# A change to a kernel

A Trainium2 kernel in raw Bass. Each change is traced through the code before it is run; then its result is given, and at the end why.

## The inputs

From the reference program:

~~~python
D_MODEL = 1024
BATCH = 1
SEQ = 256
DEPTH = 1
MEM_LEN = 256
ATT_HEADS = 8
ATT_HEAD_DIM = 64
ATT_WIDTH = ATT_HEADS * ATT_HEAD_DIM
MOBA_BLOCK = 256
MOBA_TOPK = 3
QUERY_CHUNK = 32
REL_BUCKETS = 32
REL_MAX_DIST = 128
CONV_WIDTH = D_MODEL // 2
CONV_K = 3
XATT_HEADS = 4
XATT_HEAD_DIM = 128
XATT_WIDTH = XATT_HEADS * XATT_HEAD_DIM
N_BRANCH = 3
N_EXPERTS = 32
TOP_K = 4
D_EXPERT = D_MODEL
SWIGLU_LIMIT = 7.0
SWIGLU_ALPHA = 1.702
ROUTE_BLOCK = 128
EPS = 1e-5
NEG = -1e30
IN_COLS = 3 * ATT_WIDTH + 3 * CONV_WIDTH + XATT_WIDTH + N_BRANCH * D_MODEL
kernel_name = "hybrid_moba_shortconv_xattn_moe"
_drawn_inputs = setup_inputs
def setup_inputs(seed: int = 0) -> dict:
    key = jax.random.key(seed)
    ks = jax.random.split(key, 24)
    f32 = jnp.float32
    L = DEPTH
    def nrm(k, shape, fan_in):
        return jax.random.normal(k, shape, f32) * (fan_in ** -0.5)
    def gain(k, shape):
        return 1.0 + 0.05 * jax.random.normal(k, shape, f32)
    return {
        "x": jax.random.normal(ks[0], (BATCH, SEQ, D_MODEL), f32),
        "mem": jax.random.normal(ks[1], (BATCH, MEM_LEN, D_MODEL), f32),
        "rel_bias": 0.3 * jax.random.normal(ks[2], (REL_BUCKETS, ATT_HEADS), f32),
        "norm_mix_g": gain(ks[3], (L, D_MODEL)),
        "w_in": nrm(ks[4], (L, D_MODEL, IN_COLS), D_MODEL),
        "b_gate": 0.1 * jax.random.normal(ks[5], (L, N_BRANCH, D_MODEL), f32),
        "conv_w": nrm(ks[6], (L, CONV_K, CONV_WIDTH), CONV_K),
        "norm_mem_g": gain(ks[7], (L, D_MODEL)),
        "w_mem_kv": nrm(ks[8], (L, D_MODEL, 2 * XATT_WIDTH), D_MODEL),
        "w_br_att": nrm(ks[9], (L, ATT_WIDTH, D_MODEL), ATT_WIDTH),
        "w_br_conv": nrm(ks[10], (L, CONV_WIDTH, D_MODEL), CONV_WIDTH),
        "w_br_xatt": nrm(ks[11], (L, XATT_WIDTH, D_MODEL), XATT_WIDTH),
        "w_out": nrm(ks[12], (L, D_MODEL, D_MODEL), D_MODEL),
        "norm_ffn_g": gain(ks[13], (L, D_MODEL)),
        "w_router": nrm(ks[14], (L, D_MODEL, N_EXPERTS), D_MODEL),
        "b_router": 0.01 * jax.random.normal(ks[15], (L, N_EXPERTS), f32),
        "w_gu": nrm(ks[16], (L, N_EXPERTS, D_MODEL, 2 * D_EXPERT), D_MODEL),
        "b_gu": 0.01 * jax.random.normal(ks[17], (L, N_EXPERTS, 2 * D_EXPERT), f32),
        "w_down": nrm(ks[18], (L, N_EXPERTS, D_EXPERT, D_MODEL), D_EXPERT),
        "b_down": 0.01 * jax.random.normal(ks[19], (L, N_EXPERTS, D_MODEL), f32),
        "norm_final_g": gain(ks[20], (D_MODEL,)),
    }
def setup_inputs(seed=0):
    import zlib
    import numpy as np
    out = dict(_drawn_inputs(seed))
    spreads = {}
    factors = {'norm_mem_g': 3.748, 'b_router': 3.136, 'b_gu': 8.0, 'b_down': 8.0}
    for name, (base, spread) in spreads.items():
        noise = np.random.default_rng([zlib.crc32(name.encode()), seed]).standard_normal(out[name].shape)
        drawn = base * np.exp(spread * noise) if base else spread * noise
        out[name] = __import__('jax').numpy.asarray(drawn.astype(out[name].dtype))
    for name, factor in factors.items():
        out[name] = (out[name] * factor).astype(out[name].dtype)
    return out
~~~

## The kernel

This version passes the check below. Parts that the changes do not touch are left out, as marked.

~~~python
import concourse.bass as bass
from concourse import mybir
import numpy as np
import math
from contextlib import ExitStack
P = 128
D = 1024
S = 256
M = 256
ATT_H, ATT_D = 8, 64
X_H, X_D = 4, 128
CONV = 512
E = 32
TOPK = 4
BUCKETS = 32
MAX_DIST = 128
EPS = 1e-5
NEG = -1e30
LIMIT = 7.0
ALPHA = 1.702
F = D
KC = D // P
TT = S // P
SLOTS = 64
PASSES = S // SLOTS
STEPS = PASSES * E
TOEP = 3 * P - 1
RING = 16
PIECE = 2048
DRING = 4
IN_ORDER = 4
QA, KA, VA, CB, CC, CU, QX, GL = 0, 512, 1024, 1536, 2048, 2560, 3072, 3584
PROJ = ([("w_mem_kv", 256 * j) for j in range(4)]
        + [("w_in", col + 256 * j) for col in (QA, KA, VA, CC, CU, QX, CB) for j in range(2)])
BRANCHES = [(1, "w_br_conv"), (0, "w_br_att"), (2, "w_br_xatt")]
GROUPS = [(b, w, half) for b, w in BRANCHES for half in range(2)]
N_PROJ = len(PROJ)
FIRST_HEAD = N_PROJ - ATT_H
N_MIX = N_PROJ + 3 * len(GROUPS) + 4
FIRST_CONV = PROJ.index(("w_in", CU))
HEADS = ATT_H + X_H
MIX_RING = 12
def merged_tile(n):
    return GROUPS[n // 2][2] * 4 + (n % 2) * 2
def mixer_slot(p):
    return (p + 8 - (N_MIX - MIX_RING)) % MIX_RING
def mixer_loads(p):
    return sum(mixer_slot(q) == mixer_slot(p) for q in range(p + 1))
def loads_before(slot):
    return sum(mixer_slot(q) == slot for q in range(N_MIX))
C_ID, C_TRI, C_SLOT, C_HALF, C_PICK = 0, P, 2 * P, 3 * P, 4 * P
C_KEPT = C_PICK + STEPS + 1
def shape_constants():
# ... lines 54 to 57 left out
    c[:, C_SLOT:C_SLOT + P] = np.tile(np.arange(SLOTS), 2)[None]
# ... lines 59 to 61 left out
    hot = np.zeros((BUCKETS + 1, TOEP), np.float32)
# ... lines 63 to 73 left out
def trunk_layer(nc, a, out, scratch):
    ctx = ExitStack()
    with ctx:
        build(nc, a, out, scratch, ctx)
def build(nc, a, out, scratch, ctx):
# ... lines 79 to 82 left out
    ALU = mybir.AluOpType
    ACT = mybir.ActivationFunctionType
    AX = mybir.AxisListType
    def sb(name, shape, dt=fp32):
        return nc.alloc_sbuf_tensor(name, shape, dt)
    at_of = {}
    def region(name, shape):
        tensor = sb(name, shape)
        at_of[name] = nc.sbuf_base - 4 * math.prod(shape[1:])
        return tensor
    def rounded(name, shape, where, at):
        return nc.alloc_sbuf_tensor_at(name, shape, fp32r, offset=at_of[where] + 4 * at)
    ring = region("ring", [P, RING, PIECE])
# ... lines 96 to 98 left out
    region_r = region("region_r", [P, 6152])
# ... lines 100 to 103 left out
    consts = sb("consts", [P, C_KEPT])
# ... lines 105 to 110 left out
    norm = sb("norm", [P, 4, 8])
    more_i32 = sb("more_i32", [1, 1], i32)
    best_u = sb("best_u", [P, TT, 8], u32)
    ident = consts[:, C_ID:C_ID + P]
    before = consts[:, C_TRI:C_TRI + P]
# ... lines 116 to 122 left out
    w_high = [rounded(f"w_high{n}", [P, PIECE], "ring", (13 + n) * PIECE) for n in range(3)]
    w_low = [rounded(f"w_low{n}", [P, PIECE], "ring", n * PIECE) for n in range(MIX_RING)]
# ... lines 125 to 127 left out
    memT = dring[:, 2, :].rearrange("p (c t) -> p c t", c=KC)
    memT_low = rounded("memT_low", [P, KC, M], "dring", 2 * PIECE)
    memT_high = rounded("memT_high", [P, KC, M], "dring", 3 * PIECE)
# ... lines 131 to 136 left out
    mem_nat = region_x[:, :].rearrange("p (t d) -> p t d", t=TT)
# ... lines 138 to 147 left out
    rstd_row = ring[:, 12, 0:256]
    rstd_diag = ring[:, 12, 256:512].rearrange("p (t m) -> p t m", t=TT)
    all_ones = ring[:, 12, 512:640]
    squares = ring[:, 15, :].rearrange("p (t d) -> p t d", t=TT)
# ... lines 152 to 162 left out
    table, hot = table_hot[:, 0:ATT_H], table_hot[:, ATT_H:]
    bias_of_dist = region_r[0:ATT_H, 5650:5650 + TOEP]
# ... lines 165 to 195 left out
    bank = [nc.alloc_psum_tensor(f"bank{n}", [P, 512], fp32) for n in range(8)]
    acc = [bank[0:2], bank[2:4]]
    gate_ps, lin_ps, tr_ps, y_ps = bank[4], bank[5], bank[6], bank[7]
    def sem(name):
        return ctx.enter_context(nc.semaphore(name))
    ident_in, consts_in = sem("ident_in"), sem("consts_in")
    w_high_half, w_low_half = sem("w_high_half"), sem("w_low_half")
    ones_ready, diag_ready, rstd_row_done, rstd_row_sb = sem("ones_ready"), sem("diag_ready"), sem("rstd_row_done"), sem("rstd_row_sb")
    x_in = [sem(f"x_in{t}") for t in range(TT)]
    mem_in = [sem(f"mem_in{t}") for t in range(TT)]
    table_in, flip_in, rows_in, bias_in, scratch_out = sem("table_in"), sem("flip_in"), sem("rows_in"), sem("bias_in"), sem("scratch_out")
    x_again_in, b_gu_in, b_down_in, router_in = sem("x_again_in"), sem("b_gu_in"), sem("b_down_in"), sem("router_in")
    final_gain_in, out_done, g_pairs_in = sem("final_gain_in"), sem("out_done"), sem("g_pairs_in")
    piece_in = [sem(f"piece_in{n}") for n in range(RING)]
    down_in = [sem(f"down_in{n}") for n in range(DRING)]
    pieces_used, downs_used = sem("pieces_used"), sem("downs_used")
    cols_done, dist_done, bias_flipped = sem("cols_done"), sem("dist_done"), sem("bias_flipped")
# ... lines 213 to 218 left out
    w_high_ready, w_low_ready = sem("w_high_ready"), sem("w_low_ready")
    gained, act_high, hT_parts = sem("gained"), sem("act_high"), sem("hT_parts")
# ... lines 221 to 223 left out
    cols_sb, dist_sb, mean_done, normed = sem("cols_sb"), sem("dist_sb"), sem("mean_done"), sem("normed")
# ... lines 225 to 235 left out
    sq_done, root_done, exp_done, probsT_sb = sem("sq_done"), sem("root_done"), sem("exp_done"), sem("probsT_sb")
# ... lines 237 to 240 left out
    def _(sp):
        def mixer_piece(p, src, chunks):
            if p >= MIX_RING:
                sp.wait_ge(pieces_used, p - MIX_RING + 1)
            q = mixer_slot(p)
            sp.dma_start(ring[:, q, :].rearrange("p (c n) -> p c n", c=chunks), src).then_inc(piece_in[q], 16)
        for t in range(TT):
            sp.dma_start(mem_nat[:, t, :], a["mem"][0, t * P:(t + 1) * P, :]).then_inc(mem_in[t], 16)
        p = 0
        for name, col in PROJ:
            if p == 1:
                for t in range(TT):
                    sp.dma_start(x_nat[:, t, :], a["x"][0, t * P:(t + 1) * P, :]).then_inc(x_in[t], 16)
                sp.dma_start(flip, a["consts"][:, C_KEPT:]).then_inc(flip_in, 16)
                sp.dma_start(consts[:, P:C_KEPT], a["consts"][:, P:C_KEPT]).then_inc(consts_in, 16)
            if p == 4:
                sp.wait_ge(bias_in, 16)
            mixer_piece(p, a[name][0, :, col:col + 256].rearrange("(c p) n -> p c n", p=P), KC)
            p += 1
        for b, name, half in GROUPS:
# ... lines 261 to 266 left out
        for j in range(4):
            mixer_piece(p, a["w_out"][0, j * 256:(j + 1) * 256, :].rearrange("(c p) n -> p c n", p=P), 2)
            p += 1
        sp.wait_ge(y_att_sb, ATT_H // 2 + X_H)
        sp.dma_start(x_again, a["x"][0].rearrange("(t p) d -> p t d", p=P)).then_inc(x_again_in, 16)
        def up_pair(expert, slot, m):
            sp.dma_start(ring[:, slot:slot + 2, :].rearrange("p k n -> p (k n)"),
                         a["w_gu"][0, bass.ds(expert, 1), m * 256:(m + 1) * 256, :]
                         .rearrange("e (p k) n -> p (e k n)", k=2)).then_inc(piece_in[slot], 16)
        def expert_up(expert, slot0, uses):
            for m in range(KC // 2):
                sp.wait_ge(pieces_used, uses + 2 * m + 1)
                up_pair(expert, slot0 + 2 * m, m)
        def down_piece(expert, j):
            sp.dma_start(dring[:, j, :], a["w_down"][0, bass.ds(expert, 1), j * 256:(j + 1) * 256, :]
                         .rearrange("e (p c) n -> p (e c n)", c=2)).then_inc(down_in[j], 16)
        def expert_down(expert, uses):
            for j in range(DRING):
                sp.wait_ge(downs_used, uses + j)
                down_piece(expert, j)
# ... lines 287 to 313 left out
        with sp.Fori(0, IN_ORDER) as i:
            for u in range(2):
                e = i * 2 + (e0 + u)
                expert_up(e, 8 * (1 - u), ups + e * KC)
                expert_down(e, downs + e * DRING)
        sp.wait_ge(pieces_used, more * (KC * E) + (KC * (E - 1) + N_MIX))
        sp.dma_start(b_down, a["b_down"][0]).then_inc(b_down_in, 16)
        sp.dma_start(gain_out, a["norm_final_g"].unsqueeze(0).broadcast_to([P, D])).then_inc(final_gain_in, 16)
        for t in range(TT):
            sp.wait_ge(fin_sb, t + 1)
            sp.dma_start(out[0, t * P:(t + 1) * P, :], x2[:, t, :]).then_inc(out_done, 16)
        sp.wait_ge(out_done, 16 * TT)
    @block.gpsimd
    def _(pool):
        pool.wait_ge(dist_sb, 1)
        pool.dma_start(scratch[:, 0:TOEP], bias_of_dist).then_inc(scratch_out, 16)
        pool.wait_ge(scratch_out, 16)
        pool.dma_start(bias, bass.AP(scratch.tensor, 0, [[1, P], [384, ATT_H], [1, 2 * P]])).then_inc(bias_in, 16)
        pool.wait_ge(conv_parts, 2)
        pool.dma_start(b_gu, a["b_gu"]).then_inc(b_gu_in, 16)
        pool.wait_ge(merged_sb, 2 * len(GROUPS))
        pool.dma_start(w_rt, a["w_router"][0].rearrange("(c p) e -> p c e", p=P)).then_inc(router_in, 16)
        pool.dma_start(b_rt, a["b_router"].broadcast_to([P, E])).then_inc(router_in, 16)
        pool.dma_start(g_pairs.rearrange("p (m k) -> p m k", k=2),
                       bass.AP(a["rows"].tensor, 16 * P, [[2, P], [256, 4], [1, 2]])).then_inc(g_pairs_in, 16)
    @block.scalar
    def _(act):
        act.dma_start(consts[:, 0:P], a["consts"][:, 0:P]).then_inc(ident_in, 16)
        act.dma_start(rows, a["rows"]).then_inc(rows_in, 16)
        act.dma_start(table_hot, a["table_hot"]).then_inc(table_in, 16)
        act.wait_ge(mean_done, 1)
        act.activation(norm[:, 0, 4:6], norm[:, 0, 2:4], ACT.Sqrt)
        def square_sums(src, into, n, t):
            act.activation(into[:, t, :], src[:, t, :], ACT.Square, accum_out=norm[:, n, t:t + 1]).then_inc(sq_done, 1)
        def root(n):
            act.wait_ge(mean_done, n + 2)
            act.activation(norm[:, n, 4:6], norm[:, n, 2:4], ACT.Sqrt).then_inc(root_done, 1)
        def w_high_part(p):
            if p >= N_MIX:
                return
            q = mixer_slot(p)
            act.wait_ge(piece_in[q], 16 * mixer_loads(p))
            if p >= 3:
                act.wait_ge(pieces_used, p - 2)
            act.activation(w_high[p % 3][:, :], ring[:, q, :], ACT.Copy).then_inc(w_high_ready, 1)
        def act_high_part(u, src, dst):
            act.wait_ge(gained, u + 1)
            t, half = u % 4 // 2, u % 2
            cut = (slice(None), slice(4 * half, 4 * half + 4), slice(t * P, (t + 1) * P))
            act.activation(dst[cut], src[cut], ACT.Copy).then_inc(act_high, 1)
        for u in range(4):
            act_high_part(u, memT, memT_high)
        act.wait_ge(piece_in[mixer_slot(0)], 16)
        for half, ready in enumerate((w_high_half, w_high_ready)):
            cut = slice(half * 1024, half * 1024 + 1024)
            act.activation(w_high[0][:, cut], ring[:, mixer_slot(0), cut], ACT.Copy).then_inc(ready, 1)
        for t in range(TT):
            act.wait_ge(mem_in[t], 16)
            square_sums(mem_nat, squares, 0, t)
        root(0)
        w_high_part(1)
        act.wait_ge(sq_done, TT)
        for t in range(TT):
            act.wait_ge(x_in[t], 16)
            square_sums(x_nat, squares, 1, t)
        act.wait_ge(sq_done, 2 * TT)
        root(1)
        w_high_part(2)
        act.wait_ge(x_rstd_ready, 1)
        for t in range(TT):
            act.activation(x_nat[:, t, :], x_nat[:, t, :], ACT.Copy, scale=norm[:, 1, 6 + t:7 + t]).then_inc(normed, 1)
        def exp(hh):
            act.wait_ge(top_ready, hh + 1)
            pr = probs[hh % 2]
# ... lines 388 to 399 left out
        def probsT_copy(hh):
            act.wait_ge(probsT_done, hh + 1)
            n = 384 if hh < ATT_H else 512
            act.activation(probsT[hh % 2][:, 0:n], bank[4][:, 0:n], ACT.Copy).then_inc(probsT_sb, 1)
        def pv_high(hh):
            if hh < ATT_H and hh % 2 == 0:
                return
            u, dst = ((hh // 2, y_att_high[:, hh // 2, :]) if hh < ATT_H else
                      (hh - ATT_H // 2, y_x_high[:, hh - ATT_H, :]))
            act.wait_ge(pv_done, u + 1)
            act.activation(dst, bank[5][:, 0:256], ACT.Copy).then_inc(y_att_high_ready, 1)
        def heads(j):
            if 0 <= j - 2 < HEADS:
                probsT_copy(j - 2)
            if 0 <= j - 3 < HEADS:
                pv_high(j - 3)
            if 0 <= j < HEADS:
                exp(j)
# ... lines 418 to 427 left out
        def sigmoid(n):
            b, _, half = GROUPS[n // 2]
            act.wait_ge(pieces_used, N_PROJ + 3 * (n // 2) + n % 2 + 1)
            if n >= 2:
                act.wait_ge(merged_sb, n - 1)
            for k in range(2):
                tile = b * 8 + half * 4 + (n % 2) * 2 + k
                last = act.activation(sig[n % 2][:, k * 256:k * 256 + 256], bank[n % 2][:, k * 256:k * 256 + 256],
                                      ACT.Sigmoid, bias=b_gate[:, tile:tile + 1])
            last.then_inc(gates_sb, 1)
        def merged_high_part(n):
            if n < 8:
                return
            tile = merged_tile(n)
            act.wait_ge(merged_sb, n + 1)
            act.activation(merged_high[:, tile:tile + 2, :], merged[:, tile:tile + 2, :], ACT.Copy)\
                .then_inc(merged_high_ready, 1)
# ... lines 445 to 458 left out
        for u in range(2):
            act.wait_ge(x2T_done, u + 1)
            act.activation(x2T[:, 4 * u:4 * u + 4, 0:P], bank[6 + u][:, :].rearrange("p (c t) -> p c t", c=4), ACT.Copy)\
                .then_inc(x2T_copied, 1)
        for t in range(TT):
            act.wait_ge(x2_sb, 2 * t + 2)
            act.wait_ge(sq_done, 2 * TT + t)
            square_sums(x2, squares2, 2, t)
        root(2)
        act.wait_ge(best_ready, 1)
        for t in range(TT):
            last = act.activation(elog[:, t, :], logit[:, t, :], ACT.Exp, bias=small[:, t:t + 1])
        last.then_inc(router_exp, 1)
        for t in range(TT):
            act.activation(h2[:, t, :].rearrange("p (m k q) -> p m k q", m=4, k=2),
                           x2[:, t, :].rearrange("p (m q k) -> p m k q", m=4, k=2),
                           ACT.Copy, scale=norm[:, 2, 6 + t:7 + t]).then_inc(h2_sb, 1)
        act.wait_ge(wexpT_done, 1)
        act.activation(wexpT, bank[7][0:E, 0:TT * P], ACT.Copy).then_inc(wexpT_sb, 1)
        act.wait_ge(passes_ready, 1)
        more = act.value_load(more_i32[0:1, 0:1], min_val=0, max_val=PASSES - 1)
        with act.Fori(0, more * (E // 2) + E // 2) as i:
            for u in range(2):
# ... lines 482 to 485 left out
                act.wait_ge(y_ready, s + 1)
                act.activation(unused, y_ps[:, 0:TT * P], ACT.Copy, accum_out=w_slot).then_inc(w_slot_ready, 1)
                act.wait_ge(hidT_done, s + 1)
                act.activation(hidT, gate_ps[:, :], ACT.Copy).then_inc(hidT_sb, 1)
# ... lines 490 to 495 left out
        for t in range(TT):
            act.wait_ge(acc_done, t + 1)
            for half in range(2):
                last = act.activation(h2[:, t, half * 512:half * 512 + 512], acc[t][half][:, :], ACT.Square,
                                      accum_out=norm[:, 3, 2 * t + half:2 * t + half + 1])
            last.then_inc(sq_done, 1)
            act.wait_ge(mean_done, 5 + t)
            act.activation(norm[:, 3, 6 + t:7 + t], norm[:, 3, 4 + t:5 + t], ACT.Sqrt).then_inc(root_done, 1)
    @block.vector
    def _(dve):
        steps = [0]
        def link(ins):
            steps[0] += 1
            ins.then_inc(dve_step, 1)
            dve.wait_ge(dve_step, steps[0])
        dve.memset(norm[:, 0, 2:4], 1.0).then_inc(mean_done, 1)
        dve.memset(counting[:, 1, :], 1.0)
        dve.memset(all_ones, 1.0).then_inc(ones_ready, 1)
        dve.memset(z[:, :, 0:2], 0.0)
        def rstd(n):
            dve.wait_ge(sq_done, TT * (n + 1))
            dve.tensor_scalar(norm[:, n, 2:4], norm[:, n, 0:2], 1.0 / D, EPS, ALU.mult, ALU.add).then_inc(mean_done, 1)
            dve.wait_ge(root_done, n + 1)
            ins = dve.reciprocal(norm[:, n, 6:8], norm[:, n, 4:6])
            if n == 1:
                ins.then_inc(x_rstd_ready, 1)
            else:
                link(ins)
        def with_gain(ps, gain, dst, half, t, done):
            g4 = gain[:, 4 * half:4 * half + 4].unsqueeze(2).broadcast_to([P, 4, P])
            dve.tensor_tensor(dst[:, 4 * half:4 * half + 4, t * P:(t + 1) * P],
                              ps[:, :].rearrange("p (c t) -> p c t", c=4), g4, ALU.mult).then_inc(done, 1)
        dve.wait_ge(cols_done, 1)
        dve.tensor_copy(cols[:, :], bank[2][:, 0:60]).then_inc(cols_sb, 1)
        def act_low_part(u, src, high, low):
            dve.wait_ge(act_high, u + 1)
            t, half = u % 4 // 2, u % 2
            cut = (slice(None), slice(4 * half, 4 * half + 4), slice(t * P, (t + 1) * P))
            dve.tensor_tensor(low[cut], src[cut], high[cut].bitcast(fp32), ALU.subtract).then_inc(hT_parts, 1)
        def w_low_part(p):
            if p >= N_MIX:
                return
            q = mixer_slot(p)
            dve.wait_ge(w_high_ready, p + 1)
            dve.tensor_tensor(w_low[q][:, :], ring[:, q, :], w_high[p % 3][:, :].bitcast(fp32), ALU.subtract)\
                .then_inc(w_low_ready, 1)
        dve.wait_ge(cols_sb, 1)
        for u in range(4):
            dve.wait_ge(hT_done, u + 1)
            with_gain(bank[4 + u], g_mem, memT, u % 2, u // 2, gained)
            if u:
                act_low_part(u - 1, memT, memT_high, memT_low)
        act_low_part(3, memT, memT_high, memT_low)
        for half, (high, low) in enumerate(((w_high_half, w_low_half), (w_high_ready, w_low_ready))):
            cut = slice(half * 1024, half * 1024 + 1024)
            dve.wait_ge(high, 1)
            dve.tensor_tensor(w_low[mixer_slot(0)][:, cut], ring[:, mixer_slot(0), cut], w_high[0][:, cut].bitcast(fp32),
                              ALU.subtract).then_inc(low, 1)
        dve.wait_ge(dist_done, 1)
        dve.tensor_copy(bias_of_dist, bank[3][0:ATT_H, 0:TOEP]).then_inc(dist_sb, 1)
        rstd(0)
        dve.wait_ge(ident_in, 16)
        for t in range(TT):
            dve.tensor_scalar(rstd_diag[:, t, :], ident, norm[:, 0, 6 + t:7 + t], None, ALU.mult).then_inc(diag_ready, 1)
        w_low_part(1)
        rstd(1)
        w_low_part(2)
        dve.wait_ge(rstd_row_done, 1)
        dve.tensor_copy(rstd_row, bank[2][:, 0:256]).then_inc(rstd_row_sb, 1)
        dve.wait_ge(rstd_row_sb, 1)
        def projection(u):
            dve.wait_ge(pieces_used, u + 1)
            ps = bank[u % 2][:, :].rearrange("p (k t) -> p k t", k=2)
            name, col = PROJ[u]
            if name == "w_mem_kv":
                j = col // 256
                if j < 2:
                    ins = dve.tensor_tensor(kx[:, 2 * j:2 * j + 2, :], ps,
                                            rstd_row.unsqueeze(1).broadcast_to([P, 2, S]), ALU.mult)
                else:
                    for t in range(TT):
                        ins = dve.tensor_scalar(vx[:, t, (j - 2) * 256:(j - 1) * 256], ps[:, t, :],
                                                norm[:, 0, 6 + t:7 + t], None, ALU.mult)
            elif col < VA:
                ins = dve.tensor_copy(qk[:, col // P:col // P + 2, :], ps)
            elif col < CB:
                ins = dve.tensor_copy(v_att[:, :, col - VA:col - VA + 256], ps)
            elif col >= QX:
                ins = dve.tensor_copy(qx[:, (col - QX) // P:(col - QX) // P + 2, :], ps)
            elif col >= CU:
                k = (col - CU) // P
                dve.wait_ge(proj_sb, u - 1)
                ins = dve.tensor_tensor(z[:, k:k + 2, 2:], ps, z[:, k:k + 2, 2:], ALU.mult)
            elif col >= CC:
                k = (col - CC) // P
                ins = dve.tensor_copy(z[:, k:k + 2, 2:], ps)
            else:
                k = (col - CB) // P
                ins = dve.tensor_tensor(y_conv[:, k:k + 2, :], ps, y_conv[:, k:k + 2, :], ALU.mult)
            ins.then_inc(proj_sb, 1)
            if name == "w_in" and col >= CU:
                dve.wait_ge(proj_sb, u + 1)
                c = u - FIRST_CONV
                link(dve.tensor_scalar(y_conv[:, c, :], z[:, c, 0:S], conv_w[:, c:c + 1], None, ALU.mult))
                for tap in (1, 2):
                    w = conv_w[:, 4 * tap + c:4 * tap + c + 1]
                    link(dve.scalar_tensor_tensor(y_conv[:, c, :], z[:, c, tap:tap + S], w, y_conv[:, c, :],
                                                  ALU.mult, ALU.add))
# ... lines 604 to 622 left out
        def head_norm(hh):
            dve.wait_ge(exp_done, hh + 1)
            link(dve.reciprocal(top[:, hh, :], sums[:, hh, :]))
            pr = probs[hh % 2]
            cuts = (slice(0, 256), slice(256, 384 if hh < ATT_H else 512))
            for n, cut in enumerate(cuts):
                last = dve.tensor_scalar(pr[:, cut], pr[:, cut], top[:, hh, n:n + 1], None, ALU.mult)
            last.then_inc(probs_ready, 1)
        def pv_low(hh):
            if hh < ATT_H and hh % 2 == 0:
                return
            u = hh // 2 if hh < ATT_H else hh - ATT_H // 2
            high, low, k = (y_att_high, y_att_low, hh // 2) if hh < ATT_H else (y_x_high, y_x_low, hh - ATT_H)
            dve.wait_ge(y_att_high_ready, u + 1)
            dve.tensor_tensor(low[:, k, :], bank[5][:, 0:256], high[:, k, :].bitcast(fp32), ALU.subtract)\
                .then_inc(y_att_sb, 1)
        def heads_before(j):
            if 0 <= j - 4 < HEADS:
                pv_low(j - 4)
            if 0 <= j - 1 < HEADS:
                head_norm(j - 1)
        def conv_low(k):
            dve.wait_ge(conv_high, k // 2 + 1)
            dve.tensor_tensor(y_conv_low[:, k:k + 2, :], y_conv[:, k:k + 2, :],
                              y_conv_high[:, k:k + 2, :].bitcast(fp32), ALU.subtract).then_inc(conv_parts, 1)
# ... lines 648 to 682 left out
        def merged_low_part(n):
            if n < 8:
                return
            tile = merged_tile(n)
            dve.wait_ge(merged_high_ready, n - 7)
            dve.tensor_tensor(merged_low[:, tile:tile + 2, :], merged[:, tile:tile + 2, :],
                              merged_high[:, tile:tile + 2, :].bitcast(fp32), ALU.subtract).then_inc(merged_parts, 1)
# ... lines 690 to 764 left out
        def gather_matrices(s):
            for t in range(TT):
                for k in range(2):
                    last = dve.tensor_scalar(gat[:, t, k * SLOTS:(k + 1) * SLOTS], slot_no[:, 0:SLOTS],
                                             place[:, t, bass.ds(s + k, 1)], None, ALU.is_equal)
            last.then_inc(gat_ready, 1)
        def gathered_half(ps, n, half):
            dve.tensor_tensor(xg[n][:, 4 * half:4 * half + 4, :], ps[:, :].rearrange("p (c s) -> p c s", c=4),
                              g_pairs[:, 4 * half:4 * half + 4].unsqueeze(2).broadcast_to([P, 4, 2 * SLOTS]), ALU.mult)\
                .then_inc(xg_sb, 1)
        def scatter_matrix(s):
            for t in range(TT):
                last = dve.tensor_scalar(sca[:, t, :], slot_no, place[:, t, bass.ds(s, 1)], wexp[:, t, bass.ds(s, 1)],
                                         ALU.is_equal, ALU.mult)
            last.then_inc(sca_ready, 1)
        def bias_selector(s):
            dve.tensor_scalar(sel[:, :], half_of, pick[:, bass.ds(s, 1)], None, ALU.mult).then_inc(sel_ready, 1)
# ... lines 782 to 799 left out
        last = dve.memset(place[:, :, STEPS:], -1.0)
# ... lines 801 to 810 left out
        with dve.Fori(0, more * (E // 4) + E // 4) as i:
            for u in range(4):
                s = i * 4 + u
                if u % 2 == 0:
                    dve.wait_ge(gathered, s + 2)
                    gather_matrices(s + 2)
                dve.wait_ge(pieces_used, (s + 1) * KC + N_MIX)
                dve.tensor_scalar(g_sb, gate_ps[:, :], LIMIT, None, ALU.min).then_inc(g_ready, 1)
                dve.tensor_scalar(hid, lin_ps[:, :], LIMIT, -LIMIT, ALU.min, ALU.max).then_inc(up_read, 1)
                dve.wait_ge(g_ready, s + 1)
                dve.wait_ge(up_read, s + 2)
                dve.scalar_tensor_tensor(hid, hid, 1.0, g_sb, ALU.add, ALU.mult).then_inc(hid_half, 1)
                dve.wait_ge(hid_half, s + 1)
                dve.wait_ge(sig_ready, s + 1)
                dve.tensor_tensor(hid_even_odd, hid_pairs, sg_pairs, ALU.mult).then_inc(hid_ready, 1)
                dve.wait_ge(w_slot_ready, s + 1)
                dve.tensor_scalar(scaT[u % 2][:, :, :].rearrange("p t s -> p (t s)"), y_ps[:, 0:TT * P], 0.0, None,
# ... lines 828 to 835 left out
                                         y_parts[0:64, 0:512].bitcast(fp32), ALU.mult, ALU.subtract)
                dve.scalar_tensor_tensor(y_parts[0:64, 512:1024], y_ps[64:128, :], w_slot[64:128, :],
                                         y_parts[64:128, 512:1024].bitcast(fp32), ALU.mult, ALU.subtract)\
                    .then_inc(y_ready, 1)
        dve.wait_ge(final_gain_in, 16)
        for t in range(TT):
            dve.wait_ge(sq_done, 3 * TT + t + 1)
            at = norm[:, 3, 4 + t:5 + t]
            link(dve.tensor_scalar(at, norm[:, 3, 2 * t:2 * t + 1], norm[:, 3, 2 * t + 1:2 * t + 2], 1.0 / D, ALU.add, ALU.mult))
            dve.tensor_scalar(at, at, EPS, None, ALU.add).then_inc(mean_done, 1)
            dve.wait_ge(root_done, 4 + t)
            link(dve.reciprocal(at, norm[:, 3, 6 + t:7 + t]))
            for half in range(2):
# ... lines 849 to 851 left out
    @block.tensor
    def _(pe):
        mm, transpose = pe.matmul, pe.transpose
        def parts(p, chunks):
            pe.wait_ge(w_low_ready, p + 1)
            return [w.rearrange("p (c n) -> p c n", c=chunks) for w in (w_high[p % 3][:, :], w_low[mixer_slot(p)][:, :])]
        def halves_of_first(chunks):
            pe.wait_ge(w_low_half, 1)
            return [w.rearrange("p (c n) -> p c n", c=chunks) for w in (w_high[0][:, :], w_low[mixer_slot(0)][:, :])]
        def product(dst, lhsT, rhs, at_l, at_r, first, last):
            for n, (l, r) in enumerate(((0, 0), (0, 1), (1, 0))):
                ins = mm(dst, lhsT[l][at_l], rhs[r][at_r], start=first and n == 0, stop=last and n == 2)
            return ins
        def transposed(src, u, out_bank, done):
            t, half = u // 2, u % 2
            for c in range(4):
                last = transpose(out_bank[:, c * P:(c + 1) * P], src[:, t, (4 * half + c) * P:(4 * half + c + 1) * P], ident)
            last.then_inc(done, 1)
        pe.wait_ge(ident_in, 16)
        pe.wait_ge(rows_in, 16)
        transpose(bank[2][:, 0:60], rows, ident[0:60, 0:60]).then_inc(cols_done, 1)
        for u in range(4):
            pe.wait_ge(mem_in[u // 2], 16)
            transposed(mem_nat, u, bank[4 + u], hT_done)
        pe.wait_ge(table_in, 16)
        mm(bank[3][0:ATT_H, 0:TOEP], table, hot, start=True, stop=True).then_inc(dist_done, 1)
        def projection(u):
            if u >= 2:
                pe.wait_ge(proj_sb, u - 1)
            w = parts(u, KC) if u else halves_of_first(KC)
            name, col = PROJ[u]
            src = (hT_high, hT_low) if name == "w_in" else (memT_high, memT_low)
            values = VA <= col < CB if name == "w_in" else col >= 512
            for k in range(2):
                dst, cut = bank[u % 2][:, k * 256:k * 256 + 256], slice(k * P, k * P + P)
                for c in range(KC):
                    if u == 0 and k == 0 and c == KC // 2:
                        pe.wait_ge(w_low_ready, 1)
                    narrow, wide = (slice(None), c, cut), (slice(None), c, slice(0, 256))
                    lhsT, rhs = (src, w) if values else (w, src)
                    last = product(dst, lhsT, rhs, narrow, wide, c == 0, c == KC - 1)
            last.then_inc(pieces_used, 1)
        def scores(hh):
            dst = bank[2 + hh % 2]
            if hh < ATT_H:
# ... lines 897 to 902 left out
                mm(dst[:, 0:256], q[:, P:2 * P], k, start=True, stop=True)
                mm(dst[:, 256:384], q[:, 0:P], k[:, 0:P], start=True, stop=True).then_inc(scores_done, 1)
            else:
                if hh < ATT_H + 2:
# ... lines 907 to 913 left out
        def probs_transposed(hh):
            pe.wait_ge(probs_ready, hh + 1)
            if hh:
                pe.wait_ge(probsT_sb, hh)
            pr, dst = probs[hh % 2], bank[4]
            moves = ([(0, 256), (128, 0), (256, 128)] if hh < ATT_H else
                     [(k * 256 + t * P, t * 256 + k * P) for k in range(2) for t in range(TT)])
            for to, at in moves:
                last = transpose(dst[:, to:to + P], pr[:, at:at + P], ident)
            last.then_inc(probsT_done, 1)
        def values(hh):
            pe.wait_ge(probsT_sb, hh + 1)
            pT = probsT[hh % 2]
            u = hh // 2 if hh < ATT_H else hh - ATT_H // 2
            if u:
                pe.wait_ge(y_att_sb, u)
            if hh < ATT_H:
                dst = bank[5][64 * (hh % 2):64 * (hh % 2) + 64, 0:256]
                mm(dst, v_att[:, 0, 64 * hh:64 * hh + 64], pT[:, 0:256], start=True, stop=False)
                last = mm(dst[:, P:2 * P], v_att[:, 1, 64 * hh:64 * hh + 64], pT[:, 256:384], start=False, stop=True)
                if hh % 2:
                    last.then_inc(pv_done, 1)
            else:
                x = hh - ATT_H
                dst = bank[5][:, 0:256]
                for k in range(2):
                    last = mm(dst, vx[:, k, x * P:(x + 1) * P], pT[:, k * 256:k * 256 + 256], start=(k == 0), stop=(k == 1))
                last.then_inc(pv_done, 1)
        def heads(j):
            if 0 <= j < HEADS:
                scores(j)
            if 0 <= j - 2 < HEADS:
                probs_transposed(j - 2)
            if 0 <= j - 3 < HEADS:
                values(j - 3)
        pe.wait_ge(hT_parts, 4)
        for p in range(N_PROJ):
            if p == 4:
                pe.wait_ge(hT_parts, 8)
            projection(p)
            if p == 0:
                pe.wait_ge(ones_ready, 1)
                pe.wait_ge(cols_sb, 1)
                pe.wait_ge(diag_ready, TT)
                mm(bank[2][:, 0:256], all_ones, rstd_diag.rearrange("p t m -> p (t m)"), start=True, stop=True)\
                    .then_inc(rstd_row_done, 1)
            if p == 1:
                pe.wait_ge(gained, 4)
# ... lines 962 to 964 left out
            if p in (3, 4):
                pe.wait_ge(bias_in, 16)
                pe.wait_ge(flip_in, 16)
                pe.wait_ge(rstd_row_sb, 1)
                pe.wait_ge(dist_sb, 1)
                for j in range(2 * (p - 3), 2 * (p - 2)):
                    if j >= 2:
                        pe.wait_ge(bias_sb, j - 1)
                    mm(bank[2 + j % 2][:, :], flip, bias[:, 2 * j:2 * j + 2, :].rearrange("p h k -> p (h k)"),
                       start=True, stop=True).then_inc(bias_flipped, 1)
            heads(p - FIRST_HEAD)
        def gate_logits(n):
            w = parts(N_PROJ + 3 * (n // 2) + n % 2, KC)
            if n < 2:
                pe.wait_ge(proj_sb, N_PROJ - 1 + n)
            else:
                pe.wait_ge(gates_sb, n - 1)
            for k in range(2):
                for c in range(KC):
                    last = product(bank[n % 2][:, k * 256:k * 256 + 256], w, (hT_high, hT_low),
                                   (slice(None), c, slice(k * P, (k + 1) * P)), (slice(None), c, slice(0, S)),
                                   c == 0, c == KC - 1)
            last.then_inc(pieces_used, 1)
# ... lines 988 to 1027 left out
        def scatter(n, t, stop):
            for half in range(2):
                last = mm(acc[t][half][:, :], scaT[n][:, t, :], y_parts[:, half * 512:half * 512 + 512], start=False, stop=stop)
            return last
# ... lines 1032 to 1060 left out
        def gather(ps, half):
            for c in range(4):
                for t in range(TT):
                    at = (4 * half + c) * P
                    last = mm(ps[:, c * P:(c + 1) * P], h2[:, t, at:at + P], gat[:, t, :],
                              start=(t == 0), stop=(t == TT - 1))
            last.then_inc(gathered, 1)
        def bias_rows(k):
            mm((gate_ps, lin_ps)[k][:, :], sel[:, :], b_parts[:, k * 512:k * 512 + 512], start=True, stop=False)
# ... lines 1070 to 1140 left out
_INS = ["x", "mem", "rel_bias", "norm_mix_g", "w_in", "b_gate", "conv_w", "norm_mem_g", "w_mem_kv",
        "w_br_att", "w_br_conv", "w_br_xatt", "w_out", "norm_ffn_g", "w_router", "b_router",
        "w_gu", "b_gu", "w_down", "b_down", "norm_final_g"]
def kernel(**inputs):
# ... lines 1145 to 1158 left out
    for name, value in given.items():
        arrays[f"in_{name}_dram"] = value
        args[name] = nc.dram_tensor(f"in_{name}_dram", value.shape, _mybir.dt.from_np(value.dtype), kind="ExternalInput").ap()
    out = nc.dram_tensor("out_0_dram", (1, S, D), _mybir.dt.float32, kind="ExternalOutput").ap()
    scratch = nc.dram_tensor("bias_scratch", [ATT_H, 384], _mybir.dt.float32, kind="Internal").ap()
# ... lines 1164 to 1167 left out
~~~

## The check

Each version is built for the chip and then run in the instruction-level simulator with its race detector on. The run must end, and the outputs must be finite and agree with the reference within bounds. A version can fail by a data race, a semaphore race, a deadlock, NaN or inf, wrong values, a read of memory that it has not written, or a refusal by the build. The simulator fills memory that was never written with NaN and refuses most reads of bytes that still belong to an earlier tile.

## Change 1, to the kernel above

~~~diff
--- before.py
+++ after.py
@@ -30,7 +30,7 @@
 DRING = 4
 IN_ORDER = 4
 QA, KA, VA, CB, CC, CU, QX, GL = 0, 512, 1024, 1536, 2048, 2560, 3072, 3584
-PROJ = ([("w_mem_kv", 256 * j) for j in range(4)]
+PROJ = ([("w_mem_kv", 256 * j) for j in (2, 3, 0, 1)]
         + [("w_in", col + 256 * j) for col in (QA, KA, VA, CC, CU, QX, CB) for j in range(2)])
 BRANCHES = [(1, "w_br_conv"), (0, "w_br_att"), (2, "w_br_xatt")]
 GROUPS = [(b, w, half) for b, w in BRANCHES for half in range(2)]
@@ -199,7 +199,7 @@
     def sem(name):
         return ctx.enter_context(nc.semaphore(name))
     ident_in, consts_in = sem("ident_in"), sem("consts_in")
-    w_high_half, w_low_half = sem("w_high_half"), sem("w_low_half")
+    first_half_in, w_high_half, w_low_half = sem("first_half_in"), sem("w_high_half"), sem("w_low_half")
     ones_ready, diag_ready, rstd_row_done, rstd_row_sb = sem("ones_ready"), sem("diag_ready"), sem("rstd_row_done"), sem("rstd_row_sb")
     x_in = [sem(f"x_in{t}") for t in range(TT)]
     mem_in = [sem(f"mem_in{t}") for t in range(TT)]
@@ -244,11 +244,15 @@
                 sp.wait_ge(pieces_used, p - MIX_RING + 1)
             q = mixer_slot(p)
             sp.dma_start(ring[:, q, :].rearrange("p (c n) -> p c n", c=chunks), src).then_inc(piece_in[q], 16)
-        for t in range(TT):
+        sp.dma_start(consts[:, 0:P], a["consts"][:, 0:P]).then_inc(ident_in, 16)
+        first = ring[:, mixer_slot(0), :].rearrange("p (c n) -> p c n", c=KC)
+        first_src = a["w_mem_kv"][0, :, PROJ[0][1]:PROJ[0][1] + 256].rearrange("(c p) n -> p c n", p=P)
+        for t, landed in enumerate((first_half_in, piece_in[mixer_slot(0)])):
             sp.dma_start(mem_nat[:, t, :], a["mem"][0, t * P:(t + 1) * P, :]).then_inc(mem_in[t], 16)
-        p = 0
-        for name, col in PROJ:
-            if p == 1:
+            sp.dma_start(first[:, 4 * t:4 * t + 4, :], first_src[:, 4 * t:4 * t + 4, :]).then_inc(landed, 16)
+        p = 1
+        for name, col in PROJ[1:]:
+            if p == 2:
                 for t in range(TT):
                     sp.dma_start(x_nat[:, t, :], a["x"][0, t * P:(t + 1) * P, :]).then_inc(x_in[t], 16)
                 sp.dma_start(flip, a["consts"][:, C_KEPT:]).then_inc(flip_in, 16)
@@ -338,7 +342,6 @@
                        bass.AP(a["rows"].tensor, 16 * P, [[2, P], [256, 4], [1, 2]])).then_inc(g_pairs_in, 16)
     @block.scalar
     def _(act):
-        act.dma_start(consts[:, 0:P], a["consts"][:, 0:P]).then_inc(ident_in, 16)
         act.dma_start(rows, a["rows"]).then_inc(rows_in, 16)
         act.dma_start(table_hot, a["table_hot"]).then_inc(table_in, 16)
         act.wait_ge(mean_done, 1)
@@ -361,24 +364,25 @@
             t, half = u % 4 // 2, u % 2
             cut = (slice(None), slice(4 * half, 4 * half + 4), slice(t * P, (t + 1) * P))
             act.activation(dst[cut], src[cut], ACT.Copy).then_inc(act_high, 1)
-        for u in range(4):
-            act_high_part(u, memT, memT_high)
-        act.wait_ge(piece_in[mixer_slot(0)], 16)
-        for half, ready in enumerate((w_high_half, w_high_ready)):
+        def w_high_half_part(half, ready):
             cut = slice(half * 1024, half * 1024 + 1024)
             act.activation(w_high[0][:, cut], ring[:, mixer_slot(0), cut], ACT.Copy).then_inc(ready, 1)
-        for t in range(TT):
-            act.wait_ge(mem_in[t], 16)
-            square_sums(mem_nat, squares, 0, t)
-        root(0)
+        act_high_part(0, memT, memT_high)
+        act_high_part(1, memT, memT_high)
+        act.wait_ge(first_half_in, 16)
+        w_high_half_part(0, w_high_half)
+        act_high_part(2, memT, memT_high)
+        act.wait_ge(piece_in[mixer_slot(0)], 16)
+        w_high_half_part(1, w_high_ready)
+        act_high_part(3, memT, memT_high)
         w_high_part(1)
-        act.wait_ge(sq_done, TT)
         for t in range(TT):
             act.wait_ge(x_in[t], 16)
             square_sums(x_nat, squares, 1, t)
-        act.wait_ge(sq_done, 2 * TT)
+        act.wait_ge(sq_done, TT)
+        w_high_part(2)
+        root(0)
         root(1)
-        w_high_part(2)
         act.wait_ge(x_rstd_ready, 1)
         for t in range(TT):
             act.activation(x_nat[:, t, :], x_nat[:, t, :], ACT.Copy, scale=norm[:, 1, 6 + t:7 + t]).then_inc(normed, 1)
@@ -462,7 +466,7 @@
                 .then_inc(x2T_copied, 1)
         for t in range(TT):
             act.wait_ge(x2_sb, 2 * t + 2)
-            act.wait_ge(sq_done, 2 * TT + t)
+            act.wait_ge(sq_done, TT + t)
             square_sums(x2, squares2, 2, t)
         root(2)
         act.wait_ge(best_ready, 1)
@@ -513,7 +517,8 @@
         dve.memset(all_ones, 1.0).then_inc(ones_ready, 1)
         dve.memset(z[:, :, 0:2], 0.0)
         def rstd(n):
-            dve.wait_ge(sq_done, TT * (n + 1))
+            if n:
+                dve.wait_ge(sq_done, TT * n)
             dve.tensor_scalar(norm[:, n, 2:4], norm[:, n, 0:2], 1.0 / D, EPS, ALU.mult, ALU.add).then_inc(mean_done, 1)
             dve.wait_ge(root_done, n + 1)
             ins = dve.reciprocal(norm[:, n, 6:8], norm[:, n, 4:6])
@@ -539,36 +544,48 @@
             dve.wait_ge(w_high_ready, p + 1)
             dve.tensor_tensor(w_low[q][:, :], ring[:, q, :], w_high[p % 3][:, :].bitcast(fp32), ALU.subtract)\
                 .then_inc(w_low_ready, 1)
-        dve.wait_ge(cols_sb, 1)
-        for u in range(4):
+        def first_gain(u):
             dve.wait_ge(hT_done, u + 1)
             with_gain(bank[4 + u], g_mem, memT, u % 2, u // 2, gained)
-            if u:
-                act_low_part(u - 1, memT, memT_high, memT_low)
-        act_low_part(3, memT, memT_high, memT_low)
-        for half, (high, low) in enumerate(((w_high_half, w_low_half), (w_high_ready, w_low_ready))):
+        def w_low_half_part(half, high, low):
             cut = slice(half * 1024, half * 1024 + 1024)
             dve.wait_ge(high, 1)
             dve.tensor_tensor(w_low[mixer_slot(0)][:, cut], ring[:, mixer_slot(0), cut], w_high[0][:, cut].bitcast(fp32),
                               ALU.subtract).then_inc(low, 1)
+        dve.wait_ge(cols_sb, 1)
+        first_gain(0)
+        first_gain(1)
+        act_low_part(0, memT, memT_high, memT_low)
+        act_low_part(1, memT, memT_high, memT_low)
+        first_gain(2)
+        w_low_half_part(0, w_high_half, w_low_half)
+        first_gain(3)
+        w_low_half_part(1, w_high_ready, w_low_ready)
+        act_low_part(2, memT, memT_high, memT_low)
+        act_low_part(3, memT, memT_high, memT_low)
+        w_low_part(1)
+        for t in range(TT):
+            dve.wait_ge(mem_in[t], 16)
+            link(dve.scalar_tensor_tensor(region_r[:, 0:1024], mem_nat[:, t, :], 1.0, mem_nat[:, t, :], ALU.mult, ALU.mult,
+                                          accum_out=norm[:, 0, t:t + 1]))
+        rstd(0)
+        rstd(1)
+        dve.wait_ge(ident_in, 16)
+        for t in range(TT):
+            dve.tensor_scalar(rstd_diag[:, t, :], ident, norm[:, 0, 6 + t:7 + t], None, ALU.mult).then_inc(diag_ready, 1)
+        w_low_part(2)
         dve.wait_ge(dist_done, 1)
         dve.tensor_copy(bias_of_dist, bank[3][0:ATT_H, 0:TOEP]).then_inc(dist_sb, 1)
-        rstd(0)
-        dve.wait_ge(ident_in, 16)
-        for t in range(TT):
-            dve.tensor_scalar(rstd_diag[:, t, :], ident, norm[:, 0, 6 + t:7 + t], None, ALU.mult).then_inc(diag_ready, 1)
-        w_low_part(1)
-        rstd(1)
-        w_low_part(2)
-        dve.wait_ge(rstd_row_done, 1)
-        dve.tensor_copy(rstd_row, bank[2][:, 0:256]).then_inc(rstd_row_sb, 1)
-        dve.wait_ge(rstd_row_sb, 1)
         def projection(u):
             dve.wait_ge(pieces_used, u + 1)
             ps = bank[u % 2][:, :].rearrange("p (k t) -> p k t", k=2)
             name, col = PROJ[u]
             if name == "w_mem_kv":
                 j = col // 256
+                if j == 0:
+                    dve.wait_ge(rstd_row_done, 1)
+                    dve.tensor_copy(rstd_row, bank[2][:, 0:256]).then_inc(rstd_row_sb, 1)
+                    dve.wait_ge(rstd_row_sb, 1)
                 if j < 2:
                     ins = dve.tensor_tensor(kx[:, 2 * j:2 * j + 2, :], ps,
                                             rstd_row.unsqueeze(1).broadcast_to([P, 2, S]), ALU.mult)
@@ -839,7 +856,7 @@
                     .then_inc(y_ready, 1)
         dve.wait_ge(final_gain_in, 16)
         for t in range(TT):
-            dve.wait_ge(sq_done, 3 * TT + t + 1)
+            dve.wait_ge(sq_done, 2 * TT + t + 1)
             at = norm[:, 3, 4 + t:5 + t]
             link(dve.tensor_scalar(at, norm[:, 3, 2 * t:2 * t + 1], norm[:, 3, 2 * t + 1:2 * t + 2], 1.0 / D, ALU.add, ALU.mult))
             dve.tensor_scalar(at, at, EPS, None, ALU.add).then_inc(mean_done, 1)
@@ -855,9 +872,6 @@
         def parts(p, chunks):
             pe.wait_ge(w_low_ready, p + 1)
             return [w.rearrange("p (c n) -> p c n", c=chunks) for w in (w_high[p % 3][:, :], w_low[mixer_slot(p)][:, :])]
-        def halves_of_first(chunks):
-            pe.wait_ge(w_low_half, 1)
-            return [w.rearrange("p (c n) -> p c n", c=chunks) for w in (w_high[0][:, :], w_low[mixer_slot(0)][:, :])]
         def product(dst, lhsT, rhs, at_l, at_r, first, last):
             for n, (l, r) in enumerate(((0, 0), (0, 1), (1, 0))):
                 ins = mm(dst, lhsT[l][at_l], rhs[r][at_r], start=first and n == 0, stop=last and n == 2)
@@ -867,26 +881,47 @@
             for c in range(4):
                 last = transpose(out_bank[:, c * P:(c + 1) * P], src[:, t, (4 * half + c) * P:(4 * half + c + 1) * P], ident)
             last.then_inc(done, 1)
+        pe.wait_ge(ones_ready, 1)
+        for _ in range(7):
+            mm(bank[3][:, 0:P], all_ones, all_ones, start=True, stop=True)
         pe.wait_ge(ident_in, 16)
         pe.wait_ge(rows_in, 16)
         transpose(bank[2][:, 0:60], rows, ident[0:60, 0:60]).then_inc(cols_done, 1)
         for u in range(4):
             pe.wait_ge(mem_in[u // 2], 16)
             transposed(mem_nat, u, bank[4 + u], hT_done)
-        pe.wait_ge(table_in, 16)
-        mm(bank[3][0:ATT_H, 0:TOEP], table, hot, start=True, stop=True).then_inc(dist_done, 1)
+            if u % 2:
+                for _ in range(4):
+                    mm(bank[3][:, 0:P], all_ones, all_ones, start=True, stop=True)
+        def first_projection():
+            high, low = [w.rearrange("p (c n) -> p c n", c=KC) for w in (w_high[0][:, :], w_low[mixer_slot(0)][:, :])]
+            for k in range(2):
+                dst, cut = bank[0][:, k * 256:k * 256 + 256], slice(k * P, k * P + P)
+                for half in range(2):
+                    cs = range(4 * half, 4 * half + 4)
+                    if k == 0:
+                        pe.wait_ge((w_high_half, w_high_ready)[half], 1)
+                    pe.wait_ge(act_high, 2 * k + half + 1)
+                    for c in cs:
+                        mm(dst, memT_high[:, c, cut], high[:, c, :], start=(c == 0), stop=False)
+                    pe.wait_ge(hT_parts, 2 * k + half + 1)
+                    for c in cs:
+                        mm(dst, memT_low[:, c, cut], high[:, c, :], start=False, stop=False)
+                    if k == 0:
+                        pe.wait_ge((w_low_half, w_low_ready)[half], 1)
+                    for c in cs:
+                        last = mm(dst, memT_high[:, c, cut], low[:, c, :], start=False, stop=(c == KC - 1))
+            last.then_inc(pieces_used, 1)
         def projection(u):
             if u >= 2:
                 pe.wait_ge(proj_sb, u - 1)
-            w = parts(u, KC) if u else halves_of_first(KC)
+            w = parts(u, KC)
             name, col = PROJ[u]
             src = (hT_high, hT_low) if name == "w_in" else (memT_high, memT_low)
             values = VA <= col < CB if name == "w_in" else col >= 512
             for k in range(2):
                 dst, cut = bank[u % 2][:, k * 256:k * 256 + 256], slice(k * P, k * P + P)
                 for c in range(KC):
-                    if u == 0 and k == 0 and c == KC // 2:
-                        pe.wait_ge(w_low_ready, 1)
                     narrow, wide = (slice(None), c, cut), (slice(None), c, slice(0, 256))
                     lhsT, rhs = (src, w) if values else (w, src)
                     last = product(dst, lhsT, rhs, narrow, wide, c == 0, c == KC - 1)
@@ -946,13 +981,15 @@
                 probs_transposed(j - 2)
             if 0 <= j - 3 < HEADS:
                 values(j - 3)
-        pe.wait_ge(hT_parts, 4)
+        first_projection()
+        pe.wait_ge(table_in, 16)
+        mm(bank[3][0:ATT_H, 0:TOEP], table, hot, start=True, stop=True).then_inc(dist_done, 1)
         for p in range(N_PROJ):
             if p == 4:
                 pe.wait_ge(hT_parts, 8)
-            projection(p)
-            if p == 0:
-                pe.wait_ge(ones_ready, 1)
+            if p:
+                projection(p)
+            if p == 1:
                 pe.wait_ge(cols_sb, 1)
                 pe.wait_ge(diag_ready, TT)
                 mm(bank[2][:, 0:256], all_ones, rstd_diag.rearrange("p t m -> p (t m)"), start=True, stop=True)\
~~~

### Trace

1. Hunks in order.
- `PROJ`: the memory column order becomes 512, 768, 0, 256.
- New semaphore `first_half_in`.
- SP: `ident_in` load moves here. Piece 0 goes as two halves, on `first_half_in` and `piece_in[mixer_slot(0)]`. The loop starts at p=1; x loads come at p=2.
- ScalarE: `ident` load dropped, first splits interleaved, memory squares removed, `root(0)` after the x squares, and the x2 wait becomes `TT + t`.
- VectorE: `rstd` wait becomes `TT * n`, splits interleaved, memory squares into `region_r[:, 0:1024]`, `rstd_row` copy inside `projection`, final wait `2 * TT + t + 1`.
- TensorE: warm-up matmuls into `bank[3]`, `first_projection`, the dist matmul later, the row-of-rstd matmul at p=1.

2. Slots: N_PROJ = 4+14 = 18 and N_MIX = 18+18+4 = 40, so `mixer_slot(p)` = (p+4)%12. Piece 0 is slot 4, piece 1 slot 5, piece 8 slot 0. `first[:, 0:4, :]` is columns 0..1023 of the slot and `4:8` is 1024..2047, the same cuts as `w_high_half_part`. Each half has its own semaphore: `first_half_in` reaches 16 once, and `piece_in[4]` gets 16 from the second half only. Piece 12, slot 4 again, makes it 32 and `mixer_loads(12)` is 2. The full 16 means all data landed, by the Trainium skill's DMA page. Piece 0 needs both waits, and ScalarE has both.

3. Does the interleaving deadlock? ScalarE: high(0) needs `gained` 1, high(1) needs 2, then half 0, high(2) needs 3, half 1, high(3) needs 4. VectorE: gain 0, gain 1, low 0 (`act_high` 1), low 1 (2), gain 2, low-half 0 (`w_high_half`), gain 3, low-half 1 (`w_high_ready` 1), low 2, low 3. Gain 2 precedes low-half 0, and half 0 on ScalarE comes before its wait on gain 2. Gain 3 precedes the wait on `w_high_ready`, whose increment follows high(2), needing only gain 2. No cycle.

4. `first_projection`, k=0: half 0 waits `w_high_half`, `act_high` 1, `hT_parts` 1, `w_low_half`; half 1 waits `w_high_ready` 1, `act_high` 2, `hT_parts` 2, `w_low_ready` 1. k=1 waits 3 and 4 of each. Unit u covers t=u//2, half=u%2, so 2k+half+1 is the right count. The weights for k=1 were all awaited under k=0. PROJ[0] is column 512, a values piece, so activations as lhsT and weights as rhs agree with the general path; three products per chunk remain. `start` falls on c=0 of the first product and `stop` on c=7 of the last. The k=1 start clears the bits of bank 0, but group k=0 has finished issuing and matmuls complete in order. Correct.

5. Counters. `sq_done` now rises only on ScalarE: x gives 2, x2 gives 4, final 6. `rstd(1)` waits 2, `rstd(2)` waits 4, the x2 squares wait 2 and 3, the final loop 5 and 6. `mean_done`: memset 1, then 2, 3, 4, final 5 and 6, unchanged. `root_done` is 1, 2, 3, then 4 and 5. Every count agrees.

6. `root(0)` against VectorE: after `w_low_part(1)` (`w_high_ready` 2) and the linked squares, `rstd(0)` posts `mean_done` 2 and waits `root_done` 1. ScalarE arrives there after the x squares, `sq_done` 2 and `w_high_part(2)`. That part needs only piece 2, which SP issues after the x loads and before its p=4 `bias_in` wait. `rstd(1)` then gets `root_done` 2. No cycle. Squares share ring slot 15 with `w_high[2]`; `act.wait_ge(sq_done, TT)` stands before the overwrite.

7. Are the memory sums read stale? Both `scalar_tensor_tensor` go through `link`, so `norm[:, 0, 0:2]` is awaited; the second scratch write is ordered too. Both inputs share partitions 0..127, one quadrant start. `norm[:, 0, 2:4]` is rewritten after ScalarE's early Sqrt read it; VectorE has by then waited on a later ScalarE increment, and that queue is strict FIFO.

8. Who else holds `region_r[:, 0:1024]`? The printed alias is `bias_of_dist` at 5650..6032, clear of it. The other aliases are left out. Destinations that VectorE's projections fill come later on that queue. An early resident such as the zero columns of `z`, `flip` or `x_nat` cannot be excluded or asserted; it stays a risk.

9. `mem_nat` is now read by VectorE late. The x loads were issued without a wait in the passing version too, but that alone closes nothing; mem and x had to be live together there, hence distinct bytes. ScalarE's next printed writes wait `x_rstd_ready`, after the squares; Pool starts after `dist_sb`, later still.

10. Warm-ups read `all_ones` after `ones_ready`, write columns 0..127 of `bank[3]`, and nobody reads them. The dist matmul follows on the same engine with `start=True`, and `bank[3]` is read only after `dist_done`. `bank[2]` at p=1: `cols_sb` and `diag_ready` are awaited.

11. `rstd_row`: columns 0 now occur at u=2. VectorE waits `rstd_row_done`, which TensorE posts after projection 1, before projection 2. At p=3 TensorE waits `rstd_row_sb` after projection 3, which needs `proj_sb` 2 and `w_low_ready` 4; VectorE posts it in projection 2 on `pieces_used` 3. Pieces 0 and 1 use only `norm[:, 0, 6:8]`, linked in `rstd(0)`. SP at p=4 waits `bias_in`, fed through `dist_sb`: VectorE needs pieces 0 to 2 and the x loads, issued already. Cycle-free in the printed lines.

12. Weighing: no printed line yields a fault. The riskiest new access is the scratch write to `region_r[:, 0:1024]`; `link` orders it ahead of all later VectorE writes, but its other tenants are unseen. If it fails, overwritten early contents would give a race or wrong values. The forecast is a pass.

Verdict before the run: it passes the check (chance of passing: 75 in 100).

### Result

The version passed the check. It also gave the right result on a Trainium2 chip.

## Why change 1 passed

A near version failed with a semaphore race:

~~~text
SemaphoreRace: DVE (I-965) waits for semaphore $211 sq_done >= 1, which can be met by Activation (I-576) (incremented it to 1) and also by DVE (I-963) (incremented it to 2): on hardware the wait may pass after either.
~~~

From that version to this one:

~~~diff
--- before.py
+++ after.py
@@ -380,5 +380,5 @@
             act.wait_ge(x_in[t], 16)
             square_sums(x_nat, squares, 1, t)
-        act.wait_ge(sq_done, 2 * TT)
+        act.wait_ge(sq_done, TT)
         w_high_part(2)
         root(0)
@@ -467,5 +467,5 @@
         for t in range(TT):
             act.wait_ge(x2_sb, 2 * t + 2)
-            act.wait_ge(sq_done, 2 * TT + t)
+            act.wait_ge(sq_done, TT + t)
             square_sums(x2, squares2, 2, t)
         root(2)
@@ -518,5 +518,6 @@
         dve.memset(z[:, :, 0:2], 0.0)
         def rstd(n):
-            dve.wait_ge(sq_done, TT * (n + 1))
+            if n:
+                dve.wait_ge(sq_done, TT * n)
             dve.tensor_scalar(norm[:, n, 2:4], norm[:, n, 0:2], 1.0 / D, EPS, ALU.mult, ALU.add).then_inc(mean_done, 1)
             dve.wait_ge(root_done, n + 1)
@@ -566,10 +567,6 @@
         for t in range(TT):
             dve.wait_ge(mem_in[t], 16)
-            last = dve.scalar_tensor_tensor(bias_of_dist if False else region_r[:, 0:1024], mem_nat[:, t, :], 1.0, mem_nat[:, t, :], ALU.mult, ALU.mult,
-                                            accum_out=norm[:, 0, t:t + 1])
-            last.then_inc(sq_done, 1)
-            if t == 0:
-                dve.wait_ge(sq_done, 1)
-        dve.wait_ge(sq_done, 2 * TT)
+            link(dve.scalar_tensor_tensor(region_r[:, 0:1024], mem_nat[:, t, :], 1.0, mem_nat[:, t, :], ALU.mult, ALU.mult,
+                                          accum_out=norm[:, 0, t:t + 1]))
         rstd(0)
         rstd(1)
@@ -860,5 +857,5 @@
         dve.wait_ge(final_gain_in, 16)
         for t in range(TT):
-            dve.wait_ge(sq_done, 3 * TT + t + 1)
+            dve.wait_ge(sq_done, 2 * TT + t + 1)
             at = norm[:, 3, 4 + t:5 + t]
             link(dve.tensor_scalar(at, norm[:, 3, 2 * t:2 * t + 1], norm[:, 3, 2 * t + 1:2 * t + 2], 1.0 / D, ALU.add, ALU.mult))
~~~

The near version breaks at the move of the memory square sums from ScalarE to VectorE. In the near version both engines increment `sq_done`: VectorE after each memory square, ScalarE after each x square. VectorE then runs `if t == 0: dve.wait_ge(sq_done, 1)` to await its own first square. Nothing orders the two engines' increments, so the message reports that the wait (I-965) can be met by Activation I-576, to 1, or by DVE I-963, to 2. If ScalarE comes first, the wait does not prove that the VectorE square has finished. The message decides the case: an increment that a wait does not count, but that can stand in for one that it counts, must be ordered after the wait or after the increments that the wait counts.

The passing version wraps those instructions in `link`, which increments and awaits `dve_step`, so VectorE awaits its own completion. Every printed `sq_done` increment is then on ScalarE: 2 after x, 4 after x2, 6 at the end. The counts follow: `rstd(1)` waits 2, `rstd(2)` 4, the x2 squares 2 and 3, the final loop 5 and 6. Dropping the wait from `rstd(0)` is safe because `link` has already awaited both sums. The passing version also gave the right result on a chip; no chip run of the near version is shown.

The trace in hindsight. The forecast was right. Steps 5 and 7 decided it: `sq_done` has a single incrementing engine, and the memory sums are awaited through `link`. Step 9 is false in "ScalarE's next printed writes wait `x_rstd_ready`": `w_high_part(1)`, the x squares, `w_high_part(2)`, `root(0)` and `root(1)` all write before that wait, into ring slots 14 and 15 and `norm`, not into `mem_nat`. Step 8 rested on left-out aliases of `region_r`; the passing run settles that doubt for this version. Step 12 ranked that scratch write as the riskiest access, while the near version broke on the semaphore that step 5 had closed.

To carry over. When part of a counted job moves to another engine, check that each wait on the old semaphore can still be met only by the intended increments, then recount every later threshold on it.
